# A change to a kernel

A Trainium2 kernel in Tile. Each change is traced through the code before it is run; then its result is given, and at the end why.

## The inputs

From the reference program:

~~~python
D_MODEL = 1024
BATCH = 1
SEQ = 256
DEPTH = 2
CTX_LEN = 256
GRID_W = 64
EPS = 1e-6
N_HEADS = 8
HEAD_DIM = 64
V_DIM = 2 * HEAD_DIM
Q_WIDTH = N_HEADS * 2 * HEAD_DIM
K_WIDTH = N_HEADS * 2 * HEAD_DIM
V_WIDTH = N_HEADS * V_DIM
ATTN_WIDTH = V_WIDTH
Q_BLOCK = 128
ROPE_THETA = 10000.0
AXIS_DIM = HEAD_DIM // 2
ROPE_PAIRS = AXIS_DIM // 2
POOL_WINDOWS = (2, 4, 8, 16)
POOL_GROUPS = len(POOL_WINDOWS)
POOL_WIDTH = 512
POOL_GROUP_DIM = POOL_WIDTH // POOL_GROUPS
N_BRANCHES = 2
OFF_POOL = 0
OFF_Q = OFF_POOL + POOL_WIDTH
OFF_K = OFF_Q + Q_WIDTH
OFF_V = OFF_K + K_WIDTH
OFF_G = OFF_V + V_WIDTH
IN_WIDTH = OFF_G + N_BRANCHES * D_MODEL
D_FF = 2752
N_EXPERTS = 8
TOP_K = 2
D_FF_EXPERT = 1408
N_DENSE = (DEPTH + 1) // 2
N_MOE = DEPTH // 2
kernel_name = "hybrid_pool_diffattn_moe_dit"
_drawn_inputs = setup_inputs
def setup_inputs(seed: int = 0) -> dict:
    key = jax.random.key(seed)
    ks = iter(jax.random.split(key, 32))
    def nrm(shape, scale):
        return jax.random.normal(next(ks), shape, jnp.float32) * scale
    D = D_MODEL
    return {
        "x": nrm((BATCH, SEQ, D), 1.0),
        "c": nrm((BATCH, D), 1.0),
        "ctx": nrm((BATCH, CTX_LEN, D), 1.0),
        "c_ctx": nrm((D,), 1.0),
        "w_mod": nrm((DEPTH, D, 6 * D), 0.5 * D ** -0.5),
        "b_mod": nrm((DEPTH, 6 * D), 0.02),
        "norm1_g": 1.0 + nrm((DEPTH, D), 0.02),
        "norm2_g": 1.0 + nrm((DEPTH, D), 0.02),
        "w_in": nrm((DEPTH, D, IN_WIDTH), D ** -0.5),
        "pool_w": nrm((DEPTH, POOL_GROUPS, POOL_GROUP_DIM, POOL_GROUP_DIM), POOL_GROUP_DIM ** -0.5),
        "pool_scale": 1.0 + nrm((DEPTH, POOL_WIDTH), 0.1),
        "lam_q1": nrm((DEPTH, HEAD_DIM), 0.1),
        "lam_k1": nrm((DEPTH, HEAD_DIM), 0.1),
        "lam_q2": nrm((DEPTH, HEAD_DIM), 0.1),
        "lam_k2": nrm((DEPTH, HEAD_DIM), 0.1),
        "subln_g": 1.0 + nrm((DEPTH, V_DIM), 0.02),
        "w_pool_proj": nrm((DEPTH, POOL_WIDTH, D), POOL_WIDTH ** -0.5),
        "w_attn_proj": nrm((DEPTH, ATTN_WIDTH, D), ATTN_WIDTH ** -0.5),
        "w_out": nrm((DEPTH, D, D), D ** -0.5),
        "ffn_w1": nrm((N_DENSE, D, D_FF), D ** -0.5),
        "ffn_w3": nrm((N_DENSE, D, D_FF), D ** -0.5),
        "ffn_w2": nrm((N_DENSE, D_FF, D), D_FF ** -0.5),
        "router_w": nrm((N_MOE, D, N_EXPERTS), D ** -0.5),
        "moe_w1": nrm((N_MOE, N_EXPERTS, D, D_FF_EXPERT), D ** -0.5),
        "moe_w3": nrm((N_MOE, N_EXPERTS, D, D_FF_EXPERT), D ** -0.5),
        "moe_w2": nrm((N_MOE, N_EXPERTS, D_FF_EXPERT, D), D_FF_EXPERT ** -0.5),
        "final_g": 1.0 + nrm((D,), 0.02),
    }
def setup_inputs(seed=0):
    import zlib
    import numpy as np
    out = dict(_drawn_inputs(seed))
    spreads = {}
    factors = {'norm1_g': 5.57,
     'norm2_g': 3.097,
     'lam_q1': 5.113,
     'lam_k1': 5.009,
     'lam_q2': 5.644,
     'lam_k2': 5.085,
     'subln_g': 7.727,
     'final_g': 2.796}
    for name, (base, spread) in spreads.items():
        noise = np.random.default_rng([zlib.crc32(name.encode()), seed]).standard_normal(out[name].shape)
        drawn = base * np.exp(spread * noise) if base else spread * noise
        out[name] = __import__('jax').numpy.asarray(drawn.astype(out[name].dtype))
    for name, factor in factors.items():
        out[name] = (out[name] * factor).astype(out[name].dtype)
    return out
~~~

## The kernel

This version passes the check below. Parts that the changes do not touch are left out, as marked.

~~~python
import math
from contextlib import ExitStack
import numpy as np
import concourse.bass as bass
import concourse.tile as tile
from concourse import mybir
F32 = mybir.dt.float32
F32R = mybir.dt.float32r
I32 = mybir.dt.int32
BF = mybir.dt.bfloat16
AF = mybir.ActivationFunctionType
OP = mybir.AluOpType
AX = mybir.AxisListType
PSUM = bass.MemoryType.PSUM
D, T, NT, KD = 1024, 256, 512, 8
NH, HD, PW, GRID = 8, 64, 512, 64
DFF, NE, DFE = 2752, 8, 1408
# ... lines 18 to 20 left out
MOE_COLS = ((0, 512), (512, 512), (1024, 384))
SHUF = [(j + 16) % 32 for j in range(32)]
C_BMOD, C_G1, C_G2, C_PS, C_SUB, C_LAM, C_L = 0, 48, 56, 64, 68, 69, 73
C_FIN, C_EPS, C_N = 2 * C_L, 2 * C_L + 8, 2 * C_L + 9
K_COS, K_SIN, K_ID, K_TRI, K_INV, K_IOTA, K_LT, K_N = 0, 256, 512, 640, 768, 1792, 2048, 2112
def lam_init(l):
    return 0.8 - 0.6 * math.exp(-0.3 * l)
def constants():
# ... lines 29 to 32 left out
    axis, half, pair = d // 32, (d % 32) // 16, d % 16
# ... lines 34 to 47 left out
class Stream:
    def __init__(self):
        self.parts, self.at, self.n = [], {}, 0
    def add(self, key, a):
        if a is not None:
            self.parts.append(np.ascontiguousarray(a, dtype=a.dtype).reshape(128, -1))
            n = self.parts[-1].shape[1]
            self.at[key] = (self.n, n)
            self.n += 128 * n
    def flat(self):
        return np.concatenate([p.ravel() for p in self.parts])
def blk(w):
# ... lines 60 to 68 stand in the diff
        u, q, kk, v, g = np.split(w, [512, 1536, 2560, 3584], axis=1)
        for j in range(0, 4, 2):
            s.add(("u", l, j), np.stack([blk(u[:, (j + a) * 128:(j + a + 1) * 128]) for a in (0, 1)], 1))
        for h in range(NH):
            c = slice(h * 128, (h + 1) * 128)
            s.add(("qk", l, h), np.stack([blk(q[:, c]), blk(kk[:, c])], 1))
# ... lines 75 to 97 left out
        for nm, ww in (("m1", i["moe_w1"][0, e]), ("m3", i["moe_w3"][0, e])):
# ... lines 99 to 120 left out
class Kern:
    def __init__(self, tc, st, ins, out, at):
        self.tc, self.nc, self.st, self.ins, self.out, self.at = tc, tc.nc, st, ins, out, at
        self.n = 0
    def name(self, s):
        self.n += 1
        return f"{s}_{self.n}"
    def t(self, pool, shape, dt=F32, tag=None, bufs=None):
        return pool.tile(shape, dt, name=self.name(tag), tag=tag, bufs=bufs)
    def setup(self):
        nc, tc, st = self.nc, self.tc, self.st
# ... lines 132 to 146 stand in the diff
    def late_consts(self):
# ... lines 148 to 155 stand in the diff
        nc.vector.memset(self.onesD, 1.0 / D)
        self.onesH = cp.tile([128, 128], F32, name="onesH")
        nc.vector.memset(self.onesH, 1.0 / 128)
        self.ones1 = cp.tile([128, 128], F32, name="ones1")
# ... lines 160 to 162 left out
    def bank(self, tag):
        return self.t(self.ps, [128, 512], F32, tag=tag, bufs={"mm": 3, "sc": 3, "tr": 1, "o": 1}[tag])
    def anybank(self):
        self.rr = (getattr(self, "rr", -1) + 1) % 8
        return self.bank(("mm", "sc", "mm", "sc", "tr", "mm", "sc", "o")[self.rr])
    def src(self, key):
        o, n = self.at[key]
        a = self.ins["wst"]
        return bass.AP(tensor=a.tensor, offset=a.offset + o, ap=[[n, 128], [1, n]]), n
    def wload(self, key):
        nc = self.nc
        ap, n = self.src(key)
        raw = self.t(self.wp, [128, 2048], F32, tag="raw", bufs=3)
        nc.sync.dma_start(raw[:, :n], ap)
        return self.split_w(raw, n)
    def split_w(self, raw, n, step=1024):
        nc, r = self.nc, []
        for c in range(0, n, step):
            m = min(step, n - c)
            hi = self.t(self.wp, [128, 1024], F32R, tag="whi", bufs=4)
            lo = self.t(self.wp, [128, 1024], F32R, tag="wlo", bufs=4)
            nc.scalar.copy(hi[:, :m], raw[:, c:c + m])
            nc.vector.tensor_sub(lo[:, :m], raw[:, c:c + m], hi[:, :m].bitcast(F32))
            r.append((hi, lo))
        return r
    def split(self, x, hi, lo):
        self.nc.scalar.copy(hi, x)
        self.nc.vector.tensor_sub(lo, x, hi.bitcast(F32))
    def mm3(self, out, a, b, start, stop):
        mm = self.nc.tensor.matmul
        mm(out, a[0], b[0], start=start, stop=False)
        mm(out, a[0], b[1], start=False, stop=False)
        mm(out, a[1], b[0], start=False, stop=stop)
    @staticmethod
    def wb(halves, b, n=128):
        per = 1024 // n
        hi, lo = halves[b // per]
        s = slice((b % per) * n, (b % per + 1) * n)
        return hi[:, s], lo[:, s]
# ... lines 202 to 208 stand in the diff
            nc.vector.scalar_tensor_tensor(junk, raw, 1.0, self.sil[:, s], op0=OP.mult, op1=OP.mult,
                                           accum_out=self.mod[l][:, c, k, s:s + 1])
        n = 2 if ctx else 1
        nc.vector.tensor_scalar_add(self.mod[l][:, c, k, :n], self.mod[l][:, c, k, :n],
                                    self.col(l, C_BMOD + c * 8 + k))
        if c in (1, 4):
            self.nc.vector.tensor_scalar(self.modA[:, l, c // 4, k, :n], self.mod[l][:, c, k, :n], 1.0,
                                         self.col(l, (C_G1, C_G2)[c // 4] + k), op0=OP.add, op1=OP.mult)
    def lam(self):
        nc = self.nc
        for l in range(2):
            p = self.t(self.cp, [128, 2], F32, tag="lamp", bufs=2)
            o = l * C_L + C_LAM
            nc.vector.tensor_mul(p, self.vec[:, o:o + 2], self.vec[:, o + 2:o + 4])
            b = self.bank("o")
            nc.tensor.matmul(b[:, :2], self.ones1, p, start=True, stop=True)
            e = self.t(self.cp, [128, 2], F32, tag="lame", bufs=2)
            nc.scalar.activation(e, b[:, :2], AF.Exp)
# ... lines 227 to 260 stand in the diff
        per, r = 512 // n, []
        for i in range(0, count, per):
# ... lines 263 to 286 stand in the diff
        nc.sync.dma_start(inv, self.ins["cst"][:, K_INV:K_INV + 4 * T])
        pwr = self.t(pool, [128, 512], F32, tag="pwr", bufs=1)
        nc.sync.dma_start(pwr, self.src(("pw", l))[0])
        pwh = self.t(pool, [128, 512], F32R, tag="pwh", bufs=1)
# ... lines 291 to 295 left out
        for g in range(4):
# ... lines 297 to 317 left out
            self.split(m.rearrange("p s t -> p (s t)"), mh, ml)
            if g == 0:
                self.split(pwr, pwh, pwl)
            b = self.bank("sc")
            c = slice(g * 128, (g + 1) * 128)
# ... lines 323 to 338 stand in the diff
        return hi, lo
# ... lines 340 to 368 stand in the diff
        bo = self.bank("o")
        for s in range(nq // T):
            k0, nk = (0, NT) if s == 0 else (T, T)
            kt0, nkt = k0 // 128, nk // 128
            aT = (self.t(pool, [128, nkt, T], F32R, tag=f"aTh{s}", bufs=1),
                  self.t(pool, [128, nkt, T], F32R, tag=f"aTl{s}", bufs=1))
            for qt in range(2):
                c0 = s * T + qt * 128
                sm = self.t(pool, [128, 8], F32, tag="sm", bufs=4)
                es, bs = [], []
                for m in range(2):
                    r = slice(64 * m, 64 * m + 64)
# ... lines 381 to 390 stand in the diff
                nc.vector.tensor_mul(sm[:, 7:8], sm[:, 7:8], self.lamc[:, l, 1:2])
                a = self.t(pool, [128, 512], F32, tag="a", bufs=2)
                nc.scalar.activation(a[:, :nk], es[0][:, :nk], AF.Copy, scale=sm[:, 6:7])
                nc.vector.scalar_tensor_tensor(a[:, :nk], es[1][:, :nk], sm[:, 7:8], a[:, :nk],
                                               op0=OP.mult, op1=OP.add)
                bt = self.bank("tr")
                for kt in range(nkt):
                    nc.tensor.transpose(bt[:, kt * 128:(kt + 1) * 128], a[:, kt * 128:(kt + 1) * 128], self.ident)
                c = slice(qt * 128, (qt + 1) * 128)
                self.split(bt[:, :nk].rearrange("p (k q) -> p k q", q=128), aT[0][:, :, c], aT[1][:, :, c])
# ... lines 401 to 411 stand in the diff
    def merge(self, pool, l, h, pool_y, attn_y, n, x_load):
        nc = self.nc
# ... lines 414 to 426 stand in the diff
                    self.split(y, *p)
                    psp.append(p)
                for y in attn_y:
# ... lines 430 to 435 stand in the diff
                self.mm3(pa[:, :n], self.wb(wa, k), asp[k], k == 0, k == KD - 1)
            pp = self.anybank()
            for k in range(4):
# ... lines 439 to 445 stand in the diff
            nc.vector.tensor_add(sg[0], sg[0], sg[1])
            if j < 6:
                y = (self.page(n, F32R), self.page(n, F32R))
            else:
                y = tuple(self.t(pool, [128, n], F32R, tag="y2", bufs=4) for _ in range(2))
# ... lines 451 to 466 stand in the diff
    def ffn(self, pool, h, x, n, fill):
        nc = self.nc
        for f0, f1 in FF_GROUPS:
# ... lines 470 to 482 stand in the diff
                else:
                    s3 = self.t(pool, [64, n], F32, tag="s3", bufs=1)
                    nc.scalar.activation(s1[:64], b1[:64, :n], AF.Silu)
                    nc.scalar.copy(s3, b1[64:, :n])
                    nc.vector.tensor_mul(s1[:64], s1[:64], s3)
                    self.split(s1[:64], t[0][:64], t[1][:64])
                ts.append(t)
# ... lines 490 to 505 stand in the diff
        cst = self.ins["cst"]
        nc.sync.dma_start(tab[:, :128], cst[:, K_TRI:K_TRI + 128])
        nc.sync.dma_start(tab[:, 128:448], cst[:, K_IOTA:K_IOTA + 320])
# ... lines 509 to 521 stand in the diff
                if k % 4 == 0:
                    bt[tt] = self.bank("sc")
                nc.tensor.transpose(bt[tt][:, (k % 4) * 128:(k % 4 + 1) * 128], a, self.ident)
                if k % 4 == 3:
                    self.split(bt[tt], self.tok[0][tt][k // 4], self.tok[1][tt][k // 4])
        lg = self.t(pool, [128, 2, NE], F32, tag="lg", bufs=1)
        for tt in range(2):
# ... lines 529 to 538 left out
        sel = self.t(pool, [128, 2, NE], F32, tag="sel", bufs=1)
        nc.vector.reduce_sum(sel, g4, axis=AX.X)
        nc.vector.tensor_scalar(sel, sel, 1.5, None, op0=OP.is_lt)
# ... lines 542 to 545 left out
        for tt in range(2):
# ... lines 547 to 551 left out
        for tt in range(2):
            nc.vector.tensor_scalar(gw[:, tt], gt[:, tt], mx[:, tt, 3:4], None, op0=OP.mult)
        self.gate = [self.t(pool, [128, 2, NE], F32R, tag=f"gate{i}", bufs=1) for i in range(2)]
# ... lines 555 to 558 left out
        nc.tensor.matmul(bp[:, NE:2 * NE], tri, sel[:, 1], start=False, stop=True)
        nc.tensor.matmul(bp[:, 2 * NE:3 * NE], self.ones1, sel[:, 0], start=True, stop=False)
        nc.tensor.matmul(bp[:, 2 * NE:3 * NE], self.ones1, sel[:, 1], start=False, stop=True)
        self.place = self.t(pool, [128, 2, NE], F32, tag="place", bufs=1)
        nc.vector.scalar_tensor_tensor(self.place, bp[:, :2 * NE].rearrange("p (t e) -> p t e", t=2), 1.0, sel,
                                       op0=OP.add, op1=OP.mult)
# ... lines 565 to 647 stand in the diff
            for ff in range(f, min(f + 2, 11)):
                hi, lo = w[ff - f]
                for i in range(2):
                    c = slice(i * 512, (i + 1) * 512)
                    self.mm3(bo[i], (tT[0][:, ff], tT[1][:, ff]), (hi[:, c], lo[:, c]), ff == 0, ff == 10)
        og = [[self.page(512, F32R) for _ in range(2)] for _ in range(2)]
        for i in range(2):
            o = self.t(pool, [128, 512], F32, tag="mt", bufs=2)
# ... lines 656 to 661 stand in the diff
        self.setup()
        self.ones()
        fillers = []
# ... lines 665 to 669 left out
        def fill(n):
            for _ in range(n):
                f = next(fillers, None)
                if f:
                    self.mod_tile(*f)
        with tc.tile_pool(name="start", bufs=1) as sp:
            x = []
# ... lines 677 to 691 stand in the diff
                x = []
                with tc.issue_after(after.ins):
                    for k in range(KD):
                        x.append(self.page())
                        nc.scalar.dma_start(x[k], xin[:, k])
# ... lines 697 to 726 stand in the diff
                                               op0=OP.mult, op1=OP.mult)
                nc.sync.dma_start(self.out[:, k], o)
def kernel(**inputs):
    import concourse.bacc as _bacc
    from concourse.bass_utils import run_bass_kernel_spmd as _run
    i = {k: np.asarray(v) for k, v in inputs.items()}
    st = lay_out(i)
    xx = np.concatenate([i["x"][0], i["ctx"][0]], 0)
# ... lines 735 to 740 stand in the diff
        "cst": constants(),
        "router": np.ascontiguousarray(i["router_w"][0].reshape(KD, 128, NE).transpose(1, 0, 2)),
    }
# ... lines 744 to 751 left out
~~~

## The check

Each version is built for the chip and then run in the instruction-level simulator with its race detector on. The run must end, and the outputs must be finite and agree with the reference within bounds. A version can fail by a data race, a semaphore race, a deadlock, NaN or inf, wrong values, a read of memory that it has not written, or a refusal by the build. The simulator fills memory that was never written with NaN and refuses most reads of bytes that still belong to an earlier tile. Tile gives a tile its slot at its first write; tiles of one tag take their slots in the order in which the code first writes them, while other ready work may be reordered; a deadlock over slots is found when the kernel is built. The race detector takes semaphore waits and drains, with what follows from them, as order. Queue order serves between TensorE's matmuls and transposes, except in the row-tile case below; on another engine it does not order a compute instruction's write after an earlier compute instruction's read, whatever the distance. It also counts as data races, when nothing orders them, two engines on one PSUM bank and 32-partition quadrant, reads included; two matmuls from different row tiles of one tiling mode into one bank and quadrant; and two Pool instructions in which different Q7 cores both read or both write the same 16 partitions, the cores being counted from each operand's start partition. A wait on an engine's compute instruction covers its earlier compute instructions. Most reads of SBUF or PSUM bytes last written under another tensor's name are refused, padding included.

## Change 1, to the kernel above

~~~diff
--- before.py
+++ after.py
@@ -60,9 +60,13 @@
     return w.reshape(-1, 128, w.shape[1]).transpose(1, 0, 2)
 def lay_out(i):
     s = Stream()
+    wm = i["w_mod"][0][:, :2 * D].reshape(D, 2, 4, 256).transpose(0, 2, 1, 3).reshape(D, 4, 512)
+    for g in range(4):
+        for kh in (0, 4):
+            s.add(("mod0", g, kh), blk(wm[:, g])[:, kh:kh + 4])
     for l in range(2):
         wm = i["w_mod"][l].T.reshape(6, KD, 128, D)
-        for c in range(6):
+        for c in range(2 - 2 * l, 6):
             for k in range(KD):
                 s.add(("mod", l, c, k), wm[c, k])
         w = i["w_in"][l]
@@ -132,15 +136,21 @@
         self.cp = st.enter_context(tc.tile_pool(name="consts", bufs=1))
         self.wp = st.enter_context(tc.tile_pool(name="weights", bufs=1))
         self.pg = st.enter_context(tc.tile_pool(name="pages", bufs=1))
+        self.np = st.enter_context(tc.tile_pool(name="norm", bufs=1))
         self.ps = st.enter_context(tc.tile_pool(name="psum", bufs=1, space=PSUM))
         cp = self.cp
+        self.silc = cp.tile([128, KD, 2], F32, name="silc")
+        nc.sync.dma_start(self.silc, self.ins["cc"])
+        self.vec = cp.tile([128, C_N], F32, name="vec")
+        nc.sync.dma_start(self.vec, self.ins["vec"])
+        nc.scalar.activation(self.silc, self.silc, AF.Silu)
         self.sil = cp.tile([128, 2, D], F32, name="sil")
         for j, n in enumerate(("c", "c_ctx")):
             a = self.ins[n]
-            nc.sync.dma_start(self.sil[:, j], bass.AP(tensor=a.tensor, offset=a.offset, ap=[[0, 128], [1, D]]))
-        self.vec = cp.tile([128, C_N], F32, name="vec")
-        nc.sync.dma_start(self.vec, self.ins["vec"])
+            nc.gpsimd.dma_start(self.sil[:, j], bass.AP(tensor=a.tensor, offset=a.offset, ap=[[0, 128], [1, D]]))
         nc.scalar.activation(self.sil, self.sil, AF.Silu)
+        self.ident = cp.tile([128, 128], F32, name="ident")
+        nc.gpsimd.dma_start(self.ident, self.ins["cst"][:, K_ID:K_ID + 128])
         self.mod = [cp.tile([128, 6, KD, 2], F32, name=f"mod{l}") for l in range(2)]
         self.modA = cp.tile([128, 2, 2, KD, 2], F32, name="modA")
         self.lamc = cp.tile([128, 2, 4], F32, name="lamc")
@@ -148,8 +158,6 @@
         nc, cp = self.nc, self.cp
         self.rot = cp.tile([128, 512], F32, name="rot")
         nc.sync.dma_start(self.rot, self.ins["cst"][:, K_COS:K_COS + 512])
-        self.ident = cp.tile([128, 128], F32, name="ident")
-        nc.sync.dma_start(self.ident, self.ins["cst"][:, K_ID:K_ID + 128])
     def ones(self):
         nc, cp = self.nc, self.cp
         self.onesD = cp.tile([128, 128], F32, name="onesD")
@@ -202,7 +210,7 @@
     def mod_tile(self, l, c, k, ctx=True):
         nc = self.nc
         ap, n = self.src(("mod", l, c, k))
-        raw = self.t(self.wp, [128, D], F32, tag="mraw", bufs=3)
+        raw = self.t(self.wp, [128, D], F32, tag="mraw", bufs=2)
         nc.sync.dma_start(raw, ap)
         for s in range(2 if ctx else 1):
             junk = self.t(self.wp, [128, D], BF, tag="junk", bufs=1)
@@ -227,34 +235,56 @@
             nc.vector.tensor_sub(self.lamc[:, l, 0:1], e[:, 1:2], e[:, 0:1])
             nc.vector.tensor_scalar(self.lamc[:, l, 1:2], self.lamc[:, l, 0:1], -lam_init(l), None, op0=OP.add)
             nc.vector.tensor_scalar(self.lamc[:, l, 2:3], self.col(l, C_SUB), 1.0 - lam_init(l), None, op0=OP.mult)
-    def rstd(self, pool, x, n):
+    def mod_group(self, g):
+        nc = self.nc
+        b = self.bank("tr")
+        for kh in (0, 4):
+            ap, n = self.src(("mod0", g, kh))
+            raw = self.t(self.wp, [128, 2048], F32, tag="raw", bufs=3)
+            nc.sync.dma_start(raw, ap)
+            for k in range(4):
+                nc.tensor.matmul(b[:2], self.silc[:, kh + k], raw[:, k * 512:(k + 1) * 512],
+                                 start=kh + k == 0, stop=kh + k == KD - 1)
+        row = self.t(self.np, [2, 512], F32, tag="row", bufs=1)
+        nc.scalar.copy(row, b[:2])
+        bt = self.bank("o")
+        for j in range(4):
+            nc.tensor.transpose(bt[:, 2 * j:2 * j + 2], row[:, j * 128:(j + 1) * 128], self.ident[:2, :2])
+        k = 2 * g
+        bv = bt[:, :8].rearrange("p (c k s) -> p c k s", c=2, k=2)
+        for c in range(2):
+            o = C_BMOD + c * 8 + k
+            nc.vector.tensor_add(self.mod[0][:, c, k:k + 2], bv[:, c],
+                                 self.vec[:, o:o + 2, None].to_broadcast([128, 2, 2]))
+        nc.vector.scalar_tensor_tensor(self.modA[:, 0, 0, k:k + 2], self.mod[0][:, 1, k:k + 2], 1.0,
+                                       self.vec[:, C_G1 + k:C_G1 + k + 2, None].to_broadcast([128, 2, 2]),
+                                       op0=OP.add, op1=OP.mult)
+    def tables(self):
+        self.tc.keep_in_program_order(self.nc.scalar.preload_act_table_set("natural_log_exp_and_others"))
+    def rstd(self, x):
         nc = self.nc
         acc = None
         b = self.bank("o")
         for k in range(KD):
-            sq = self.t(pool, [128, n], F32, tag="sq", bufs=2)
+            sq = self.t(self.np, [128, T], F32, tag="sq", bufs=2)
             nc.scalar.activation(sq, x[k], AF.Square)
             if k == KD - 1:
-                nc.tensor.matmul(b[:, :n], self.onesD, acc, start=True, stop=False)
-                nc.tensor.matmul(b[:, :n], self.onesD, sq, start=False, stop=True)
+                nc.tensor.matmul(b[:, :T], self.onesD, acc, start=True, stop=False)
+                nc.tensor.matmul(b[:, :T], self.onesD, sq, start=False, stop=True)
             elif acc is None:
                 acc = sq
             else:
-                a2 = self.t(pool, [128, n], F32, tag="acc", bufs=2)
+                a2 = self.t(self.np, [128, T], F32, tag="acc", bufs=2)
                 nc.vector.tensor_add(a2, acc, sq)
                 acc = a2
-        r = self.t(pool, [128, n], F32, tag="rstd", bufs=1)
-        nc.scalar.activation(r, b[:, :n], AF.Ln, bias=self.vec[:, C_EPS:C_EPS + 1])
+        r = self.t(self.np, [128, T], F32, tag="rstd", bufs=2)
+        nc.scalar.activation(r, b[:, :T], AF.Ln, bias=self.vec[:, C_EPS:C_EPS + 1])
         nc.scalar.activation(r, r, AF.Exp, scale=-0.5)
         return r
-    def norm_tile(self, pool, x, r, l, which, k, n, out):
-        nc = self.nc
-        xn = self.t(pool, [128, n], F32, tag="xn", bufs=2)
-        nc.vector.tensor_mul(xn, x, r)
-        for s in range(n // T):
-            c = slice(s * T, (s + 1) * T)
-            nc.scalar.activation(out[:, c], xn[:, c], AF.Identity, scale=self.modA[:, l, which, k, s:s + 1],
-                                 bias=self.mod[l][:, 3 * which, k, s:s + 1])
+    def scaled(self, x, gain, r):
+        u = self.t(self.np, [128, T], F32, tag="u", bufs=3)
+        self.nc.vector.scalar_tensor_tensor(u, x, gain, r, op0=OP.mult, op1=OP.mult)
+        return u
     def page(self, n=512, dt=F32):
         return self.t(self.pg, [128, n], dt, tag="pg", bufs=28)
     def half_pages(self, n, count):
@@ -263,24 +293,28 @@
             p = self.page()
             r += [p[:, j * n:(j + 1) * n] for j in range(per)]
         return r
-    def modulated(self, pool, x, l, which, n, before=None):
-        r = self.rstd(pool, x, n)
-        h = []
+    def modulated(self, x, l, which, before=None):
+        nc = self.nc
+        r = [self.rstd([xk[:, s * T:(s + 1) * T] for xk in x]) for s in range(2)]
+        h = [(self.page(NT, F32R), self.page(NT, F32R)) for _ in range(KD)]
         for k in range(KD):
             if before:
                 before(k)
-            hf = self.t(pool, [128, n], F32, tag="hf", bufs=2)
-            self.norm_tile(pool, x[k], r, l, which, k, n, hf)
-            hi, lo = self.page(n, F32R), self.page(n, F32R)
-            self.split(hf, hi, lo)
-            h.append((hi, lo))
+        for s in range(2):
+            c = slice(s * T, (s + 1) * T)
+            for k in range(KD):
+                u = self.scaled(x[k][:, c], self.modA[:, l, which, k, s:s + 1], r[s])
+                shift = self.mod[l][:, 3 * which, k, s:s + 1]
+                hi, lo = h[k]
+                nc.scalar.activation(hi[:, c], u, AF.Identity, bias=shift)
+                nc.vector.scalar_tensor_tensor(lo[:, c], u, shift, hi[:, c].bitcast(F32), op0=OP.add, op1=OP.subtract)
         return h
     @staticmethod
     def cols(h, a, b):
         return h[0][:, a:b], h[1][:, a:b]
-    def proj(self, out, w, b0, h, n):
+    def proj(self, out, w, b0, h, n, c0=0):
         for k in range(KD):
-            self.mm3(out[:, :n], self.wb(w, b0 + k), self.cols(h[k], 0, n), k == 0, k == KD - 1)
+            self.mm3(out[:, c0:n], self.wb(w, b0 + k), self.cols(h[k], c0, n), k == 0, k == KD - 1)
     def pool_branch(self, pool, l, h, n):
         nc = self.nc
         inv = self.t(pool, [128, 4 * T], F32, tag="inv", bufs=1)
@@ -323,16 +357,20 @@
             self.mm3(b[:, :n], (pwh[:, c], pwl[:, c]), (mh, ml), True, True)
             nc.scalar.activation(out[g], b[:, :n], AF.Copy, scale=self.col(l, C_PS + g))
         return out
-    def rope(self, pool, b, n, tag, key):
+    def rope(self, pool, b, n, tag, scale):
         nc = self.nc
         f = self.t(pool, [128, 512], F32, tag="qf", bufs=2)
         sh = self.t(pool, [128, T], F32, tag="sh", bufs=2)
         nc.vector.stream_shuffle(sh, b[:, :T], SHUF)
-        nc.vector.tensor_mul(f[:, :T], b[:, :T], self.rot[:, :T])
-        nc.vector.tensor_mul(sh, sh, self.rot[:, T:])
+        if scale == 1.0:
+            nc.vector.tensor_mul(f[:, :T], b[:, :T], self.rot[:, :T])
+            nc.vector.tensor_mul(sh, sh, self.rot[:, T:])
+        else:
+            nc.vector.scalar_tensor_tensor(f[:, :T], b[:, :T], scale, self.rot[:, :T], op0=OP.mult, op1=OP.mult)
+            nc.vector.scalar_tensor_tensor(sh, sh, scale, self.rot[:, T:], op0=OP.mult, op1=OP.mult)
         nc.vector.tensor_add(f[:, :T], f[:, :T], sh)
         if n > T:
-            nc.scalar.copy(f[:, T:n], b[:, T:n])
+            nc.scalar.activation(f[:, T:n], b[:, T:n], AF.Copy, scale=scale)
         hi = self.t(pool, [128, 512], F32R, tag=tag + "h", bufs=2)
         lo = self.t(pool, [128, 512], F32R, tag=tag + "l", bufs=2)
         self.split(f[:, :n], hi[:, :n], lo[:, :n])
@@ -340,29 +378,29 @@
     def heads(self, pool, l, h, nq):
         nc = self.nc
         out = self.half_pages(nq, NH)
-        V = {}
+        V = None
         for hd in range(NH):
             if hd % 2 == 0:
                 wv = self.wload(("v", l, hd))
-                for a in range(2):
-                    V[hd + a] = (self.t(pool, [128, 4, 128], F32R, tag="vh", bufs=3),
-                                 self.t(pool, [128, 4, 128], F32R, tag="vl", bufs=3))
-                for tt in range(4):
+                V = (self.t(pool, [128, 4, 256], F32R, tag="vh", bufs=2),
+                     self.t(pool, [128, 4, 256], F32R, tag="vl", bufs=2))
+                for tt in range(0, 4, 2):
                     b = self.bank("mm")
-                    for k in range(KD):
-                        self.mm3(b[:, :T], self.cols(h[k], tt * 128, (tt + 1) * 128), self.wb(wv, k, 256),
-                                 k == 0, k == KD - 1)
-                    for a in range(2):
-                        c = slice(a * 128, (a + 1) * 128)
-                        self.split(b[:, c], V[hd + a][0][:, tt], V[hd + a][1][:, tt])
+                    for t2 in range(2):
+                        for k in range(KD):
+                            c = (tt + t2) * 128
+                            self.mm3(b[:, t2 * T:(t2 + 1) * T], self.cols(h[k], c, c + 128), self.wb(wv, k, 256),
+                                     k == 0, k == KD - 1)
+                    self.split(b.rearrange("p (t c) -> p t c", t=2), V[0][:, tt:tt + 2], V[1][:, tt:tt + 2])
             wqk = self.wload(("qk", l, hd))
             bq = self.bank("mm")
             self.proj(bq, wqk, 0, h, nq)
-            q = self.rope(pool, bq, nq, "q", hd)
+            q = self.rope(pool, bq, nq, "q", HD ** -0.5)
             bk = self.bank("mm")
             self.proj(bk, wqk, 8, h, NT)
-            k = self.rope(pool, bk, NT, "k", hd)
-            self.attend(pool, l, q, k, V[hd], nq, out[hd])
+            k = self.rope(pool, bk, NT, "k", 1.0)
+            c = slice(hd % 2 * 128, (hd % 2 + 1) * 128)
+            self.attend(pool, l, q, k, (V[0][:, :, c], V[1][:, :, c]), nq, out[hd])
         return out
     def attend(self, pool, l, q, k, v, nq, y):
         nc = self.nc
@@ -381,10 +419,9 @@
                     b = self.bank("sc")
                     self.mm3(b[:, :nk], (q[0][r, c0:c0 + 128], q[1][r, c0:c0 + 128]),
                              (k[0][r, k0:k0 + nk], k[1][r, k0:k0 + nk]), True, True)
-                    nc.vector.reduce_max(sm[:, m:m + 1], b[:, :nk], axis=AX.X)
-                    nc.vector.tensor_scalar(sm[:, 2 + m:3 + m], sm[:, m:m + 1], -0.125, None, op0=OP.mult)
+                    nc.vector.reduce_max(sm[:, m:m + 1], b[:, :nk], axis=AX.X, negate=True)
                     e = self.t(pool, [128, 512], F32, tag="e", bufs=3)
-                    nc.scalar.activation(e[:, :nk], b[:, :nk], AF.Exp, scale=0.125, bias=sm[:, 2 + m:3 + m],
+                    nc.scalar.activation(e[:, :nk], b[:, :nk], AF.Exp, bias=sm[:, m:m + 1],
                                          accum_out=sm[:, 4 + m:5 + m])
                     es.append(e)
                 nc.vector.reciprocal(sm[:, 6:8], sm[:, 4:6])
@@ -401,11 +438,11 @@
             for kt in range(nkt):
                 self.mm3(bo[:, s * T:(s + 1) * T], (v[0][:, kt0 + kt], v[1][:, kt0 + kt]),
                          (aT[0][:, kt], aT[1][:, kt]), kt == 0, kt == nkt - 1)
-        sq = self.t(pool, [128, 512], F32, tag="osq", bufs=1)
+        sq = self.t(pool, [128, 512], F32, tag="e", bufs=3)
         nc.scalar.activation(sq[:, :nq], bo[:, :nq], AF.Square)
         bm = self.bank("tr")
         nc.tensor.matmul(bm[:, :nq], self.onesH, sq[:, :nq], start=True, stop=True)
-        r = self.t(pool, [128, 512], F32, tag="ors", bufs=1)
+        r = self.t(pool, [128, 512], F32, tag="e", bufs=3)
         nc.scalar.activation(r[:, :nq], bm[:, :nq], AF.Ln, bias=self.vec[:, C_EPS:C_EPS + 1])
         nc.scalar.activation(r[:, :nq], r[:, :nq], AF.Exp, scale=-0.5)
         nc.vector.scalar_tensor_tensor(y, bo[:, :nq], self.lamc[:, l, 2:3], r[:, :nq], op0=OP.mult, op1=OP.mult)
@@ -414,13 +451,14 @@
         asp, psp = [], []
         Y = []
         wo = None
+        gates = {}
+        def gate(j):
+            wg = self.wload(("g", l, j))
+            gates[j] = [self.anybank(), self.anybank()]
+            for a in range(2):
+                self.proj(gates[j][a], wg, 8 * a, h, n)
+        gate(0)
         for j in range(KD):
-            wg = self.wload(("g", l, j))
-            bs = []
-            for a in range(2):
-                b = self.anybank()
-                self.proj(b, wg, 8 * a, h, n)
-                bs.append(b)
             if j == 0:
                 for y in pool_y:
                     p = [self.t(pool, [128, n], F32R, tag="ysp", bufs=24) for _ in range(2)]
@@ -430,6 +468,9 @@
                     p = [self.t(pool, [128, n], F32R, tag="ysp", bufs=24) for _ in range(2)]
                     self.split(y, *p)
                     asp.append(p)
+            if j + 1 < KD:
+                gate(j + 1)
+            bs = gates.pop(j)
             wa = self.wload(("ap", l, j))
             pa = self.anybank()
             for k in range(KD):
@@ -439,7 +480,7 @@
                 self.mm3(pp[:, :n], self.wb(wa, 8 + k), psp[k], k == 0, k == 3)
             sg = []
             for a, pb in ((0, pp), (1, pa)):
-                s = self.t(pool, [128, n], F32, tag="sg", bufs=4)
+                s = self.t(pool, [128, n], F32, tag="sg", bufs=2)
                 sig = nc.scalar.activation(s, bs[a][:, :n], AF.Sigmoid)
                 nc.vector.tensor_mul(s, s, pb[:, :n])
                 sg.append(s)
@@ -451,16 +492,18 @@
             self.split(sg[0], *y)
             Y.append(y)
         x = x_load(sig)
-        for j in range(KD):
-            if j % 2 == 0:
-                wo = self.wload(("o", l, j))
-            b = self.anybank()
-            for k in range(KD):
-                self.mm3(b[:, :n], self.wb(wo, (j % 2) * 8 + k), Y[k], k == 0, k == KD - 1)
-            self.add_res(x[j], b, l, 2, j, n)
+        for j0 in range(0, KD, 2):
+            wo = self.wload(("o", l, j0))
+            bs = [self.anybank() for _ in range(2)]
+            for c0, c1 in ((0, n),) if j0 < 6 or n == T else ((0, T), (T, n)):
+                for j in (j0, j0 + 1):
+                    for k in range(KD):
+                        self.mm3(bs[j - j0][:, c0:c1], self.wb(wo, (j - j0) * 8 + k), self.cols(Y[k], c0, c1),
+                                 k == 0, k == KD - 1)
+                    self.add_res(x[j], bs[j - j0], l, 2, j, c0, c1)
         return x
-    def add_res(self, x, b, l, c, k, n):
-        for s in range(n // T):
+    def add_res(self, x, b, l, c, k, c0, c1):
+        for s in range(c0 // T, c1 // T):
             r = slice(s * T, (s + 1) * T)
             self.nc.vector.scalar_tensor_tensor(x[:, r], b[:, r], self.mod[l][:, c, k, s:s + 1], x[:, r],
                                                 op0=OP.mult, op1=OP.add)
@@ -470,13 +513,16 @@
             ts = []
             for f in range(f0, f1):
                 w = self.wload(("f13", f))
+                cs = ((0, T), (T, n)) if f < 2 else ((0, n),)
                 b1 = self.anybank()
-                self.proj(b1, w, 0, h, n)
+                for c0, c1 in cs:
+                    self.proj(b1, w, 0, h, c1, c0)
                 t = tuple(self.t(pool, [128, n], F32R, tag="t", bufs=20) for _ in range(2))
                 s1 = self.t(pool, [128, n], F32, tag="s1", bufs=2)
                 if f < 21:
                     b3 = self.anybank()
-                    self.proj(b3, w, 8, h, n)
+                    for c0, c1 in cs:
+                        self.proj(b3, w, 8, h, c1, c0)
                     nc.scalar.activation(s1, b1[:, :n], AF.Silu)
                     nc.vector.tensor_mul(s1, s1, b3[:, :n])
                     self.split(s1, *t)
@@ -490,16 +536,24 @@
                 fill(f)
             nf = f1 - f0
             w = {}
-            for j in range(KD):
-                b = self.anybank()
-                for f in range(nf):
-                    i = j * nf + f
-                    if i // 16 not in w:
-                        w[i // 16] = self.wload(("f2", f0, i // 16 * 16))
-                    m = 64 if f0 + f == 21 else 128
-                    a = self.wb(w[i // 16], i % 16)
-                    self.mm3(b[:, :n], (a[0][:m], a[1][:m]), (ts[f][0][:m], ts[f][1][:m]), f == 0, f == nf - 1)
-                self.add_res(x[j], b, 0, 5, j, n)
+            parts = ((range(KD), ((0, n),)),)
+            if f1 == 22:
+                parts = ((range(4), ((0, n),)), (range(4, KD), ((0, T), (T, n))))
+            for js, cs in parts:
+                bs = {}
+                for c0, c1 in cs:
+                    for j in js:
+                        if j not in bs:
+                            bs[j] = self.anybank()
+                        for f in range(nf):
+                            i = j * nf + f
+                            if i // 16 not in w:
+                                w[i // 16] = self.wload(("f2", f0, i // 16 * 16))
+                            m = 64 if f0 + f == 21 else 128
+                            a = self.wb(w[i // 16], i % 16)
+                            self.mm3(bs[j][:, c0:c1], (a[0][:m], a[1][:m]),
+                                     (ts[f][0][:m, c0:c1], ts[f][1][:m, c0:c1]), f == 0, f == nf - 1)
+                        self.add_res(x[j], bs[j], 0, 5, j, c0, c1)
     def route(self, pool, x):
         nc = self.nc
         tab = self.t(pool, [128, 448], F32, tag="tab", bufs=1)
@@ -509,13 +563,14 @@
         tri, self.iota, lt = tab[:, :128], tab[:, 128:384], tab[:, 384:448]
         rw = self.t(pool, [128, KD, NE], F32, tag="rw", bufs=1)
         nc.sync.dma_start(rw, self.ins["router"])
-        r = self.rstd(pool, x, T)
+        r = self.rstd(x)
         self.tok = [[[self.page(512, F32R) for _ in range(2)] for _ in range(2)] for _ in range(2)]
         bl = [self.bank("mm") for _ in range(2)]
         bt = {}
         for k in range(KD):
             hf = self.t(pool, [128, T], F32, tag="hf", bufs=2)
-            self.norm_tile(pool, x[k], r, 1, 1, k, T, hf)
+            u = self.scaled(x[k], self.modA[:, 1, 1, k, 0:1], r)
+            nc.scalar.activation(hf, u, AF.Identity, bias=self.mod[1][:, 3, k, 0:1])
             for tt in range(2):
                 a = hf[:, tt * 128:(tt + 1) * 128]
                 nc.tensor.matmul(bl[tt][:, :NE], a, rw[:, k], start=k == 0, stop=k == KD - 1)
@@ -565,83 +620,83 @@
         nc.vector.tensor_scalar(self.place, self.place, -1.0, None, op0=OP.add)
         self.most = self.t(pool, [128, 1], I32, tag="most", bufs=1)
         nc.vector.reduce_max(self.most, bp[:, 2 * NE:3 * NE], axis=AX.X)
-    def experts(self, pool, x, slot0):
-        nc = self.nc
-        for e in range(0, NE, 2):
-            P = self.t(pool, [128, 2, 2, 128], F32R, tag="P", bufs=2)
+    def gather(self, pool, p, slot0):
+        nc = self.nc
+        e = 2 * p
+        P = self.t(pool, [128, 2, 2, 128], F32R, tag="P", bufs=2)
+        for tt in range(2):
+            for a in range(2):
+                nc.vector.tensor_scalar(P[:, tt, a], self.iota[:, slot0:slot0 + 128],
+                                        self.place[:, tt, e + a:e + a + 1], None, op0=OP.is_equal)
+        hg = [[self.t(pool, [128, KD, 128], F32R, tag=f"hg{i}", bufs=3) for i in range(2)] for _ in range(2)]
+        for k in range(KD):
+            b = self.anybank() if p == 0 else self.bank(("o", "mm")[k % 2])
+            c = slice(k % 4 * 128, (k % 4 + 1) * 128)
+            for i in range(2):
+                for tt in range(2):
+                    nc.tensor.matmul(b[:, i * 256:(i + 1) * 256], self.tok[i][tt][k // 4][:, c],
+                                     P[:, tt].rearrange("p a s -> p (a s)"), start=tt == 0, stop=tt == 1)
+            for a in range(2):
+                nc.scalar.copy(hg[a][0][:, k], b[:, a * 128:(a + 1) * 128])
+                nc.vector.tensor_copy(hg[a][1][:, k], b[:, 256 + a * 128:256 + (a + 1) * 128])
+        PT = self.page(512, F32R).rearrange("p (a t) -> p a t", a=2)
+        bt = self.bank("tr")
+        for a in range(2):
             for tt in range(2):
+                nc.tensor.transpose(bt[:, (a * 2 + tt) * 128:(a * 2 + tt + 1) * 128],
+                                    P[:, tt, a].bitcast(F32), self.ident)
+        nc.scalar.copy(PT, bt.rearrange("p (a t) -> p a t", a=2))
+        bg = self.bank("o")
+        gs = self.t(pool, [128, 2], F32, tag="gs", bufs=2)
+        for a in range(2):
+            n = 0
+            for i in range(2):
+                for tt in range(2):
+                    nc.tensor.matmul(bg[:, a * 8:a * 8 + 8], P[:, tt, a], self.gate[i][:, tt],
+                                     start=n == 0, stop=n == 3)
+                    n += 1
+            nc.vector.tensor_copy(gs[:, a:a + 1], bg[:, a * 8 + e + a:a * 8 + e + a + 1])
+        return [(hg[a], PT[:, a], gs[:, a:a + 1]) for a in range(2)]
+    def scatter(self, x, sel, og):
+        nc = self.nc
+        for k in range(0, KD, 2):
+            b = self.bank("o")
+            for kk in (k, k + 1):
+                n = 0
                 for a in range(2):
-                    nc.vector.tensor_scalar(P[:, tt, a], self.iota[:, slot0:slot0 + 128],
-                                            self.place[:, tt, e + a:e + a + 1], None, op0=OP.is_equal)
-            hg = [self.t(pool, [128, KD, 256], F32R, tag=f"hg{i}", bufs=2) for i in range(2)]
-            for k in range(KD):
-                b = self.anybank() if e == 0 else self.bank(("o", "sc")[k % 2])
-                c = slice(k % 4 * 128, (k % 4 + 1) * 128)
-                for i in range(2):
-                    for tt in range(2):
-                        nc.tensor.matmul(b[:, i * 256:(i + 1) * 256], self.tok[i][tt][k // 4][:, c],
-                                         P[:, tt].rearrange("p a s -> p (a s)"), start=tt == 0, stop=tt == 1)
-                nc.scalar.copy(hg[0][:, k], b[:, :256])
-                nc.vector.tensor_copy(hg[1][:, k], b[:, 256:])
-            PT = self.t(pool, [128, 2, 256], F32R, tag="PT", bufs=2)
-            bt = self.bank("tr")
-            for a in range(2):
-                for tt in range(2):
-                    nc.tensor.transpose(bt[:, (a * 2 + tt) * 128:(a * 2 + tt + 1) * 128],
-                                        P[:, tt, a].bitcast(F32), self.ident)
-            nc.scalar.copy(PT, bt.rearrange("p (a t) -> p a t", a=2))
-            bg = self.bank("o")
-            gs = self.t(pool, [128, 2], F32, tag="gs", bufs=2)
-            for a in range(2):
-                n = 0
-                for i in range(2):
-                    for tt in range(2):
-                        nc.tensor.matmul(bg[:, a * 8:a * 8 + 8], P[:, tt, a], self.gate[i][:, tt],
+                    for i in range(2):
+                        nc.tensor.matmul(b[:, (kk - k) * T:(kk - k + 1) * T],
+                                         og[a][i][kk // 4][:, kk % 4 * 128:(kk % 4 + 1) * 128], sel[a][1],
                                          start=n == 0, stop=n == 3)
                         n += 1
-            for a in range(2):
-                nc.vector.tensor_copy(gs[:, a:a + 1], bg[:, a * 8 + e + a:a * 8 + e + a + 1])
-            og = []
-            for a in range(2):
-                og.append(self.expert(pool, e + a, hg, a, gs[:, a:a + 1]))
-            for k in range(0, KD, 2):
-                b = self.bank("o")
-                for kk in (k, k + 1):
-                    n = 0
-                    for a in range(2):
-                        for i in range(2):
-                            nc.tensor.matmul(b[:, (kk - k) * T:(kk - k + 1) * T],
-                                             og[a][i][kk // 4][:, kk % 4 * 128:(kk % 4 + 1) * 128], PT[:, a],
-                                             start=n == 0, stop=n == 3)
-                            n += 1
-                    self.add_res(x[kk], b[:, (kk - k) * T:(kk - k + 1) * T], 1, 5, kk, T)
-    def expert(self, pool, e, hg, a, gcol):
-        nc = self.nc
-        s0 = slice(a * 128, (a + 1) * 128)
-        tT = [self.t(pool, [128, 11, 128], F32R, tag=f"tT{i}", bufs=1) for i in range(2)]
-        for c0, cn in MOE_COLS:
-            bs = []
-            for nm in ("m1", "m3"):
-                b = self.bank("mm")
-                for kh in (0, 4):
-                    ap, n = self.src((nm, e, c0, kh))
-                    raw = self.t(self.wp, [128, 2048], F32, tag="raw", bufs=3)
-                    nc.sync.dma_start(raw[:, :n], ap)
-                    w = self.split_w(raw, n, 2 * cn)
-                    for k in range(4):
-                        hi, lo = w[k // 2]
-                        c = slice((k % 2) * cn, (k % 2 + 1) * cn)
-                        self.mm3(b[:, :cn], (hg[0][:, kh + k, s0], hg[1][:, kh + k, s0]), (hi[:, c], lo[:, c]),
-                                 kh + k == 0, kh + k == KD - 1)
-                bs.append(b)
-            t = self.t(pool, [128, 512], F32, tag="mt", bufs=2)
-            nc.scalar.activation(t[:, :cn], bs[0][:, :cn], AF.Silu)
-            nc.vector.tensor_mul(t[:, :cn], t[:, :cn], bs[1][:, :cn])
-            bt = self.bank("tr")
-            for c in range(0, cn, 128):
-                nc.tensor.transpose(bt[:, c:c + 128], t[:, c:c + 128], self.ident)
-            f = slice(c0 // 128, (c0 + cn) // 128)
-            self.split(bt[:, :cn].rearrange("p (f s) -> p f s", s=128), tT[0][:, f], tT[1][:, f])
+                self.add_res(x[kk], b[:, (kk - k) * T:(kk - k + 1) * T], 1, 5, kk, 0, T)
+    def hidden(self, pool, e, hg, tT, ci):
+        nc = self.nc
+        c0, cn = MOE_COLS[ci]
+        bs = []
+        for nm in ("m1", "m3"):
+            b = self.bank("mm")
+            for kh in (0, 4):
+                ap, n = self.src((nm, e, c0, kh))
+                raw = self.t(self.wp, [128, 2048], F32, tag="raw", bufs=3)
+                nc.sync.dma_start(raw[:, :n], ap)
+                w = self.split_w(raw, n, 2 * cn)
+                for k in range(4):
+                    hi, lo = w[k // 2]
+                    c = slice((k % 2) * cn, (k % 2 + 1) * cn)
+                    self.mm3(b[:, :cn], (hg[0][:, kh + k], hg[1][:, kh + k]), (hi[:, c], lo[:, c]),
+                             kh + k == 0, kh + k == KD - 1)
+            bs.append(b)
+        t = self.t(pool, [128, 512], F32, tag="mt", bufs=2)
+        nc.scalar.activation(t[:, :cn], bs[0][:, :cn], AF.Silu)
+        nc.vector.tensor_mul(t[:, :cn], t[:, :cn], bs[1][:, :cn])
+        bt = self.bank("tr")
+        for c in range(0, cn, 128):
+            nc.tensor.transpose(bt[:, c:c + 128], t[:, c:c + 128], self.ident)
+        f = slice(c0 // 128, (c0 + cn) // 128)
+        self.split(bt[:, :cn].rearrange("p (f s) -> p f s", s=128), tT[0][:, f], tT[1][:, f])
+    def project(self, pool, e, tT, gcol):
+        nc = self.nc
         bo = [self.bank("sc") for _ in range(2)]
         for f in range(0, 11, 2):
             w = self.wload(("m2", e, f))
@@ -656,6 +711,27 @@
             nc.scalar.activation(o, bo[i], AF.Copy, scale=gcol)
             self.split(o, og[0][i], og[1][i])
         return og
+    def experts(self, pool, x, slot0):
+        sel = {}
+        og = {}
+        tTs = {}
+        def hidden(e, ci):
+            if e < NE:
+                if ci == 0:
+                    tTs[e] = [self.t(pool, [128, 11, 128], F32R, tag=f"tT{i}", bufs=2) for i in range(2)]
+                self.hidden(pool, e, sel[e // 2][e % 2][0], tTs[e], ci)
+        sel[0] = self.gather(pool, 0, slot0)
+        for ci in range(3):
+            hidden(0, ci)
+        for e in range(NE):
+            hidden(e + 1, 0)
+            og[e] = self.project(pool, e, tTs[e], sel[e // 2][e % 2][2])
+            if e % 2 == 0 and e + 2 < NE:
+                sel[e // 2 + 1] = self.gather(pool, e // 2 + 1, slot0)
+            hidden(e + 1, 1)
+            hidden(e + 1, 2)
+            if e % 2 == 1:
+                self.scatter(x, sel[e // 2], [og[e - 1], og[e]])
     def run(self):
         nc, tc = self.nc, self.tc
         xin = self.ins["xT"]
@@ -677,15 +753,12 @@
             for k in range(KD):
                 x.append(self.t(sp, [128, NT], F32, tag="x0", bufs=KD))
                 nc.sync.dma_start(x[k], xin[:, k])
-            def before(k):
-                self.mod_tile(0, 0, k)
-                self.mod_tile(0, 1, k)
-            h = self.modulated(sp, x, 0, 0, NT, before)
+            self.tables()
+            h = self.modulated(x, 0, 0, lambda k: None if k % 2 else self.mod_group(k // 2))
             self.late_consts()
             self.lam()
             py = self.pool_branch(sp, 0, h, NT)
         with tc.tile_pool(name="heads0", bufs=1) as hp:
-            self.fill = fill
             ay = self.heads(hp, 0, h, NT)
         with tc.tile_pool(name="merge0", bufs=1) as mp:
             def x_load(after):
@@ -697,30 +770,34 @@
                 return x
             fill(8)
             x = self.merge(mp, 0, h, py, ay, NT, x_load)
+        fill(16)
+        self.tables()
+        h = self.modulated(x, 0, 1)
+        fill(8)
         with tc.tile_pool(name="ffn", bufs=1) as fp:
-            fill(16)
-            h = self.modulated(fp, x, 0, 1, NT)
-            fill(8)
             self.ffn(fp, h, x, NT, lambda f: fill(2 if f < 18 else 3))
-        with tc.tile_pool(name="pool1", bufs=1) as sp:
-            fill(99)
-            xl = self.half_pages(T, KD)
-            for k in range(KD):
-                nc.scalar.copy(xl[k], x[k][:, :T])
-            h = self.modulated(sp, x, 1, 0, NT)
-            py = self.pool_branch(sp, 1, h, T)
+        fill(99)
+        self.tables()
+        h = self.modulated(x, 1, 0)
+        xl = self.half_pages(T, KD)
+        for k in range(KD):
+            nc.scalar.copy(xl[k], x[k][:, :T])
         with tc.tile_pool(name="heads1", bufs=1) as hp:
             ay = self.heads(hp, 1, h, T)
+        with tc.tile_pool(name="pool1", bufs=1) as sp:
+            py = self.pool_branch(sp, 1, h, T)
         with tc.tile_pool(name="merge1", bufs=1) as mp:
             self.merge(mp, 1, h, py, ay, T, lambda after: xl)
         with tc.tile_pool(name="moe", bufs=1) as ep:
+            self.tables()
             self.route(ep, xl)
             self.experts(ep, xl, 0)
             most = nc.values_load(self.most[:1, :1], min_val=0, max_val=T)
             with tc.If(most > 128):
                 self.experts(ep, xl, 128)
         with tc.tile_pool(name="fin", bufs=1) as ep:
-            r = self.rstd(ep, xl, T)
+            self.tables()
+            r = self.rstd(xl)
             for k in range(KD):
                 o = self.t(ep, [128, T], F32, tag="fo", bufs=3)
                 nc.vector.scalar_tensor_tensor(o, xl[k], self.vec[:, C_FIN + k:C_FIN + k + 1], r,
@@ -735,6 +812,7 @@
     arrays = {
         "wst": st.flat(),
         "xT": np.ascontiguousarray(xx.reshape(NT, KD, 128).transpose(2, 1, 0)),
+        "cc": np.ascontiguousarray(np.stack([i["c"].reshape(KD, 128).T, i["c_ctx"].reshape(KD, 128).T], 2)),
         "c": np.ascontiguousarray(i["c"].reshape(1, D)),
         "c_ctx": np.ascontiguousarray(i["c_ctx"].reshape(1, D)),
         "vec": vectors(i),
~~~

### Trace

1. Hunks in order.
- `lay_out`: adds `("mod0", g, kh)`, drops `("mod", 0, 0..1, k)`.
- `setup`: `norm` pool, `silc`, earlier `vec` and `ident`, Pool-queue DMAs; `late_consts` loses `ident`.
- `mod_tile`: `mraw` 3 to 2.
- `mod_group`, `tables`, `rstd`, `scaled`, `modulated`, `proj`: new norm path, banks "tr" and "o", pages.
- `rope`, `heads`, `attend`: scale moved into q, `V` tiles per head pair, negated max, `osq`/`ors` moved to tag `e`.
- `merge`, `add_res`, `ffn`: gates one step ahead, split columns.
- `route`, `gather`, `scatter`, `hidden`, `project`, `experts`: expert pipeline, tags `hg`, `tT`, `P`, `gs`, `pg`.
- `run`, `kernel`: reordering, input `cc`.

2. Is the `mod0` layout consistent? `reshape(D, 2, 4, 256).transpose(0, 2, 1, 3)` puts column c*1024+g*256+r at group g, position c*256+r. `blk(...)[:, kh:kh+4]` is [128,4,512], 2048 per partition, which fills `raw`. For g=0 the group holds features k=0,1; for g=3, k=6,7. Transpose j reads row columns j*128, so j=2c+kk, and writes `bt[:, 2j:2j+2]`. The view `(c k s)` reads the same order. `cc` is [128,8,2], matching `silc[:, kh + k]` as a [128,2] stationary operand. Each chain starts at kh+k=0 and stops at 7. Layout is right.

3. Do the bias and gain match? `o = C_BMOD + c*8 + k` with width 2 broadcast over s gives [128,2,2], the shape of `mod[0][:, c, k:k+2]`. The old form added `col(l, C_BMOD + c * 8 + k)` to both streams. `modA[:, 0, 0, k:k+2]` is (scale+1)*g1, as before. Each vector instruction has at most one PSUM tensor. Does anything still load the dropped mod keys? The printed direct calls were in the removed `before`; the filler list is left out, though the layer-0 pacing (8 before merge, 16 before norm2, 8 after) is unchanged and fits c=2, 3-4, 5. Layer 1 keeps all six, since `range(2 - 2*l, 6)` starts at 0.

4. Who writes `ident` before the first transpose? `setup` issues the Pool DMA, and `mod_group` comes later in program order, so Tile orders it. `row` covers partitions 0-1 and the transpose uses `ident[:2, :2]`, both from partition 0. `silc` is loaded, then activated in place, then read.

5. Can banks "tr"/"o" stall in the first norm? Both `rstd` calls run first, each releasing "o" at the Ln. Then every `mod_group` takes "tr", releases it at the row copy, takes "o" and releases it after the adds. No holder waits for a later tile. In `rstd`, `sq` has two slots: sq0 serves as `acc`, sq1 is added, and both free before sq2. Two `rstd` slots hold `r[0]` and `r[1]`.

6. Does `modulated` compute the same value? u = x*gain*r; hi = u+shift; lo = (u+shift)-hi. ScalarE's affine is a single-rounding FMA per the Trainium skill's ScalarE page, so scale 1 gives the same fp32 sum before F32R rounding. Each page is written in both column halves before `proj` reads it.

7. Page count against 28. After layer-0 merge: x 8 + h 16 = 24. Layer 1: x 8 + h 16 + `xl` 4 = 28, exactly full; the copies into `xl` need no further page and then free x. `heads1` adds 4 after that. MoE: `xl` 4, `tok` 8, two experts' `og` 8, two `PT` 2: 22. No shortage.

8. Are the scores right? q is scaled by 0.125 in both the rotary part and `f[:, T:n]`, k by 1.0. With `negate=True`, `sm[:, m]` is -max and is the Exp bias. A power of two scales exactly. Columns 2-3 of `sm` lose writer and readers together.

9. `V`: `b` holds two 256-column groups. The second `start` clears bits only, and the first group is already complete, so its data stays (PSUM page of the Trainium skill). The split reads [128,2,256] into `V[0][:, tt:tt+2]`; tt=0,2 cover four tiles. The `attend` call slices 128 columns for head parity. Tag `e`: the last `es` pair dies before `sq` and `r` need slots.

10. Can `merge` deadlock on banks? Relative allocations: gate0 0-1, gate1 2-3, pa0 4, pp0 5, gate2 6-7, pa1 8, pp1 9. Gate1 is used until pp1, a span of indices 2..9, eight consecutive. The cycle gives eight consecutive requests 3 mm, 3 sc, 1 tr, 1 o, so every request finds a slot. At the end j=7 adds no gate. `sg` with two slots holds one j's pair. The final `wo` pair splits columns for j0=6; each half is a closed group before the other's `start`.

11. `ffn`: for f<2, `proj(..., c1, c0)` addresses `out[:, c0:c1]` with matching h columns. In the last group, four banks from consecutive `anybank` calls fit (at most two of a tag). Weights for j=4..7 are used in two passes; `whi` has 4 slots, two per load, so at most two blocks may be live. `FF_GROUPS` is left out; nf of 2, 4 or 6 gives at most two blocks. Nothing printed establishes a failure.

12. Expert pipeline. `hg` has three slots per tag: gather 0 uses two; gather 1, at e=0, takes the third and expert 0's, whose `hidden` calls are all done. Gather 2, at e=2, takes those of experts 1 and 2, both read out; expert 3's stays. `tT` with two slots holds e and e+1; e-1's was released by `project(e-1)`. `gs` and `PT` of pair p survive until e=2p+1, with only pair p+1 added. At e=7 `hidden(8, ·)` is skipped and `scatter` uses og 6 and 7. Banks mm, tr, sc, o are each released within their call. `PT` is [128,2,256], written whole, and `sel[a][1]` is [128,256].

13. Space. Consts about 14176 bytes with padding; weights 24576+32768+8192+2048=67584; pages 57344; norm 2048*4+3072=11264. Sum 150368. `heads0`: V 16384, qf 4096, sh 2048, q/k 16384, aT 12288, sm 128, e 6144, a 4096 = 61568. Total 211936 against about 208 KiB, leaving about 900. Merge: 49152+8192+4096=61440, less. MoE printed large tiles: about 59400 plus small ones, inside about 62400. Tight, but it fits unless omitted lines add more.

14. `tables` preloads the set holding both Ln and Exp; the skill says the back end places a load before activations needing one. The order of `heads1` before `pool1` moves reads of h, among other work, and h stays live into `merge`.

15. Weighing: no certain fault is met. The remaining doubts are the 1 KiB margin and the unseen `FF_GROUPS`. The riskiest new access is the rotating `hg` slot in gather p+1, closed by `hidden(e + 1, 2)` of the preceding trip, which finishes the reads of the expert being replaced. The forecast is a pass.

Verdict before the run: it passes the check (chance of passing: 82 in 100).

### Result

The version deadlocked.

~~~text
DeadlockException: Deadlock detected!
Tile pg_1941_9923 (needed by I-9925, InstTensorCopy from kernel.py::197) is waiting for a slot of tag 'pg' of pool 'pages' (bufs=28); all of that tag's slots are held by pg_1416_7183, pg_1417_7184, pg_1418_7185, pg_1419_7186, pg_1420_7187, pg_1421_7188, pg_1422_7189, pg_1423_7190, pg_1424_7191, pg_1425_7192, pg_1426_7193, pg_1427_7194, pg_1428_7195, pg_1429_7196, pg_1430_7197, pg_1431_7198, pg_1448_7263, pg_1449_7264, pg_1450_7265, pg_1451_7266, pg_1869_9447, pg_1870_9448, pg_1887_9566, pg_1888_9567, pg_1905_9685, pg_1906_9686, pg_1923_9804, pg_1924_9805.
Tile sg_1958_10038 (needed by I-10039, InstActivation from kernel.py::484) is waiting for a slot of tag 'sg' of pool 'merge1' (bufs=2); all of that tag's slots are held by sg_1939_9916, sg_1957_10035.
Tile sc_1967_10057 (needed by I-10082, InstMatmult from kernel.py::201) is waiting for a slot of tag 'sc' of pool 'psum' (bufs=3); all of that tag's slots are held by sc_1931_9819, sc_1948_9937, sc_1955_9997.
Tile mm_1985_10200 (needed by I-10201, InstMatmult from kernel.py::201) is waiting for a slot of tag 'mm' of pool 'psum' (bufs=3); all of that tag's slots are held by mm_1949_9938, mm_1966_10056, mm_1974_10141.
Tile whi_1993_10230 (needed by I-10232, InstTensorCopy from kernel.py::192) is waiting for a slot of tag 'whi' of pool 'weights' (bufs=4); all of that tag's slots are held by whi_1964_10052, whi_1980_10167, whi_1982_10171, whi_1991_10226.
Tile raw_2011_10410 (needed by I-10411, InstDMACopy from kernel.py::184) is waiting for a slot of tag 'raw' of pool 'weights' (bufs=3); all of that tag's slots are held by raw_1990_10224, raw_1997_10286, raw_2004_10348.
If the tiles on a line above must be live at the same time, raise bufs= for their tag or give some of them another tag.
  line 825, in kernel: with tile.TileContext(nc) as tc, ExitStack() as es:
~~~

## Trying a fix

All 28 `pg` slots are held: 16 `h` pages (1416 to 1431), four `xl` pages (1448 to 1451) and the eight `Y` pages of j=0 to 3 in `merge1`. `pg_1941` is j=4's. Six page pairs for `Y` make 16+4+12=32. The old kernel had this excess too; with four `sg` slots it could run ahead until the last gate had read `h`. The change's `bufs=2` stops that: `sg_1939` keeps j=4's sum, `sg_1957` is j=5's first, `sg_1958` waits. So `sc_1931` (gate 5) and `sc_1955` (pa of 5) stay held, with `sc_1948` (gate 6); `sc_1967`, gate 7's second bank, waits, and `h` never frees. Step 7 left out `Y`. A repair must decouple `Y` from `h`. A third `sg` slot would overrun step 13's total in `merge0`; in `merge1` tiles are half as wide, so its pool can hold all of `Y`.

~~~diff
--- before.py
+++ after.py
@@ -486,8 +486,8 @@
                 sg.append(s)
             nc.vector.tensor_add(sg[0], sg[0], sg[1])
-            if j < 6:
+            if n > T and j < 6:
                 y = (self.page(n, F32R), self.page(n, F32R))
             else:
-                y = tuple(self.t(pool, [128, n], F32R, tag="y2", bufs=4) for _ in range(2))
+                y = tuple(self.t(pool, [128, n], F32R, tag="y2", bufs=4 if n > T else 16) for _ in range(2))
             self.split(sg[0], *y)
             Y.append(y)
~~~

With n equal to T all sixteen `Y` tiles get `y2` slots, so `merge1` asks for no page and each `sg` sum is split and freed at once. The pool needs 24576 for `ysp`, 16384 for `y2` and 2048 for `sg`, 43008 bytes, below the 61440 of `merge0`, which is unchanged and holds 16+12=28 pages. The expert pipeline counts at most 22 pages. What remains is a later fault that the deadlock hid. Chance of passing: 77 in 100.

The patched version passed the check.

The run confirms that `merge1` no longer waits for pages and that no later fault stops the check; the patched version was not run on a chip. The patch cures the fault. It adds no wait, and gives up 12288 bytes more of `y2` in `merge1`. "A repair must decouple `Y` from `h`" is too strong: four `sg` slots where n is T would let the loop run ahead again at 1024 bytes a slot, though that was not run.

## Why change 1 failed

The rule, from the message: a tile waits while all slots of its tag are held. Before the change, four `sg` slots protected these lines. j=4 and j=5 could each park one sum that waited for a page, while j=6 and j=7 split theirs into `y2`. The last gates then ran and freed `h`, so a shortage of pages was only a delay.

On a chip. The build stops while the instructions are being ordered, so no program exists and nothing reaches a chip.

The trace in hindsight. Steps 7 and 10 went wrong. Step 7 counted layer 1 as "x 8 + h 16 + `xl` 4 = 28", added "`heads1` adds 4 after that", then jumped to the MoE, past the phase in which `merge` takes pages while later gates still read `h`. The sum was available from the printed lines.

Step 10 ran the bank rotation alone and said of the other tag: "`sg` with two slots holds one j's pair". It assumed that `self.split(sg[0], *y)` always runs at once. That split needs a page, so `sg[0]` can stay held past its j, and the banks then stall with it. The diff's `bufs=4` to `bufs=2` was the cue to ask what the extra slots had absorbed.

Step 15 named the `hg` rotation as riskiest; the page tag in `merge` was. The bank span itself, indices 2 to 9, is counted rightly; that "every request finds a slot" follows from it only when nothing stalls. The patched version passed with two `sg` slots and the early gates kept.

To carry over. When a change lowers a tag's `bufs` or issues producers earlier, count the live slots of every shared tag in each phase, and follow a full tag through the tiles that its waiting instruction keeps held.
